# A change to a kernel

A Trainium2 kernel in raw Bass. Each change is traced through the code before it is run; then its result is given, and at the end why.

## The inputs

From the reference program:

~~~python
D_MODEL = 2048
BATCH = 1
SEQ = 256
DEPTH = 2
N_MIXERS = 2
POOL_WINDOWS = (2, 4, 8, 16)
N_POOL_GROUPS = len(POOL_WINDOWS)
POOL_GROUP = D_MODEL // N_POOL_GROUPS
RET_HEADS = 8
RET_QK_DIM = D_MODEL
RET_V_DIM = 2 * D_MODEL
RET_HEAD_QK = RET_QK_DIM // RET_HEADS
RET_HEAD_V = RET_V_DIM // RET_HEADS
RET_CHUNK = 128
ROPE_BASE = 10000.0
D_FF = 4 * D_MODEL
N_POOL_LAYERS = (DEPTH + 1) // 2
N_RET_LAYERS = DEPTH // 2
EPS = 1e-6
ADA_SCALE = 0.5
kernel_name = 'hybrid_pool_retention_adaln_trunk'
_drawn_inputs = setup_inputs
def setup_inputs(seed: int = 0) -> dict:
    key = jax.random.key(seed)
    ks = jax.random.split(key, 13)
    D = D_MODEL
    nrm = jax.random.normal
    x = nrm(ks[0], (BATCH, SEQ, D), jnp.float32)
    c = nrm(ks[1], (BATCH, D), jnp.float32)
    ada_w = nrm(ks[2], (DEPTH, 2, D, 3 * D), jnp.float32) * (ADA_SCALE * D ** -0.5)
    ada_b = nrm(ks[3], (DEPTH, 2, 3 * D), jnp.float32) * 0.02
    norm_g = 1.0 + 0.05 * nrm(ks[4], (DEPTH, 2, D), jnp.float32)
    pool_w = nrm(ks[5], (N_POOL_LAYERS, N_POOL_GROUPS, POOL_GROUP, POOL_GROUP), jnp.float32) * POOL_GROUP ** -0.5
    pool_scale = 1.0 + 0.1 * nrm(ks[6], (N_POOL_LAYERS, D), jnp.float32)
    ret_w_in = nrm(ks[7], (N_RET_LAYERS, D, 2 * RET_QK_DIM + 2 * RET_V_DIM), jnp.float32) * D ** -0.5
    ret_w_out = nrm(ks[8], (N_RET_LAYERS, RET_V_DIM, D), jnp.float32) * RET_V_DIM ** -0.5
    mlp_w1 = nrm(ks[9], (DEPTH, D, D_FF), jnp.float32) * D ** -0.5
    mlp_w2 = nrm(ks[10], (DEPTH, D_FF, D), jnp.float32) * D_FF ** -0.5
    final_g = 1.0 + 0.05 * nrm(ks[11], (D,), jnp.float32)
    return {'x': x, 'c': c, 'ada_w': ada_w, 'ada_b': ada_b, 'norm_g': norm_g,
            'pool_w': pool_w, 'pool_scale': pool_scale, 'ret_w_in': ret_w_in, 'ret_w_out': ret_w_out,
            'mlp_w1': mlp_w1, 'mlp_w2': mlp_w2, 'final_g': final_g}
def setup_inputs(seed=0):
    import zlib
    import numpy as np
    out = dict(_drawn_inputs(seed))
    spreads = {}
    factors = {}
    for name, (base, spread) in spreads.items():
        noise = np.random.default_rng([zlib.crc32(name.encode()), seed]).standard_normal(out[name].shape)
        drawn = base * np.exp(spread * noise) if base else spread * noise
        out[name] = __import__('jax').numpy.asarray(drawn.astype(out[name].dtype))
    for name, factor in factors.items():
        out[name] = (out[name] * factor).astype(out[name].dtype)
    return out
~~~

## The kernel

This version passes the check below. Parts that the changes do not touch are left out, as marked.

~~~python
from contextlib import ExitStack
import numpy as np
import concourse.bass as bass
from concourse import mybir
ALU = mybir.AluOpType
ACT = mybir.ActivationFunctionType
AX_X = mybir.AxisListType.X
F32 = mybir.dt.float32
F32R = mybir.dt.float32r
P = 128
D = 2048
S = 256
TT = S // P
KT = D // P
FF = 4 * D
NB = 512
CH = 8
CK = KT // CH
RING = 4
LEAD = RING
AW = 1024
SEG = KT * D // AW
HEADS = 8
GROUP_HEADS = 4
# ... lines 25 to 29 left out
UNIT = {
    "m1": dict(U=1, E=1, SQ=1),
    "m2": dict(U=1, E=1, XA=1),
    "q": dict(U=1, E=1, RO=1),
    "k": dict(U=1, E=1, RO=1),
    "g": dict(U=1, E=1),
# ... lines 36 to 42 stand in the diff
    def add(self, **more):
        for k, v in more.items():
            self.n[k] += v
    def unit(self, kind):
        self.add(**UNIT[kind])
    def of(self, k):
        per = self.per.get(k, 0)
        return self.n[k] if self.reg is None or per == 0 else self.reg * per + self.n[k]
    def enter(self, reg, per):
        self.reg, self.per, self.kept = reg, per, dict(self.n)
    def leave(self, trips):
        for k in self.NAMES:
            seen = self.n[k] - self.kept[k]
            assert seen <= self.per.get(k, 0), (k, seen, self.per)
            self.n[k] = self.kept[k] + trips * self.per.get(k, 0)
        self.reg, self.per = None, {}
# ... lines 59 to 65 stand in the diff
M_ROUND = dict(U=8, E=8, SQ=4, XA=4, TB=8, TL=8, SB=3)
R_ROUND = dict(U=16, E=20, XA=4, RO=4, TB=16, TL=8, SC=4, Y=4, AD=SEG, SG=1, CS=1, SB=3)
def mlp_round(plan):
    spread, what = plan
    return dict(M_ROUND, AD=sum(spread), SG=1 if what else 0, CS=1 if what == "col" else 0)
MLP_PLAN = {
# ... lines 72 to 83 left out
DVE_STEPS = {3: {1: [("probs", 0)]}, 4: {3: [("norm", 0)]}, 5: {1: [("probs", 1)], 3: [("lo", 0)]},
# ... lines 85 to 87 left out
def program(nc, x_in, c_in, ada_w, ada_b, norm_g, pool_w, pool_scale, ret_w_in, ret_w_out, mlp_w1, mlp_w2,
            final_g, ident_in, cos_in, sin_in, decay_in, rcount_in, out):
    with ExitStack() as ctx:
        def sb(name, shape, dt=F32):
            return ctx.enter_context(nc.sbuf_tensor(name, shape, dt))
        def sem(name):
            return ctx.enter_context(nc.semaphore(name))
        raw = sb("raw", [P, RING, CK, NB])
        w_hi = sb("w_hi", [P, RING, CK, NB], F32R)
# ... lines 97 to 102 stand in the diff
        a_hi = sb("a_hi", [P, KT, S], F32R)
        a_lo = sb("a_lo", [P, KT, S], F32R)
        gate = sb("gate", [P, D])
        ev = sb("ev", [P, 2, TT, NB])
        ident = sb("ident", [P, P])
        ones = sb("ones", [P, P])
        diag = sb("diag", [P, TT, P])
# ... lines 110 to 112 left out
        mod_col = sb("mod_col", [P, 8, KT])
        gain_col = sb("gain_col", [P, 4, KT])
        cond = sb("cond", [P, KT])
# ... lines 116 to 121 left out
        minus_half = sb("minus_half", [P, TT])
        y_stats = sb("y_stats", [P, TT, 6])
        y_mv = sb("y_mv", [P, TT, 2])
        y_var = sb("y_var", [P, TT])
        y_rstd = sb("y_rstd", [P, TT])
        scratch = sb("scratch", [P, 8192 + 384])
        h32 = scratch[:, 0:4096].rearrange("p (k t) -> p k t", k=KT)
        win = [scratch[:, 4096 + 1024 * i:5120 + 1024 * i].rearrange("p (k t) -> p k t", k=4) for i in range(2)]
        layer_scale = scratch[:, 6144:8192]
        hbuf = [scratch[:, 512 * i:512 * (i + 1)].rearrange("p (k t) -> p k t", k=2) for i in range(2)]
# ... lines 132 to 142 left out
        acc = [[ctx.enter_context(nc.psum_tensor(f"acc{p}{t}", [P, NB], F32)) for t in range(TT)] for p in range(2)]
        tb = [ctx.enter_context(nc.psum_tensor(f"tb{i}", [P, NB], F32)) for i in range(2)]
        mod_ps = ctx.enter_context(nc.psum_tensor("mod_ps", [P, NB], F32))
        score_ps = ctx.enter_context(nc.psum_tensor("score_ps", [P, NB], F32))
        raw_in = [sem(f"raw_in{i}") for i in range(RING)]
        ada_in = [sem(f"ada_in{i}") for i in range(RING)]
# ... lines 149 to 157 left out
        ones_set = sem("ones_set")
# ... lines 159 to 167 left out
        tr_done = sem("tr_bank_filled")
        tevac = sem("tr_bank_evacuated")
        tlo = sem("tr_bank_split")
# ... lines 171 to 179 left out
        var_done = sem("y_var_done")
        z_rstd = sem("y_rstd_done")
# ... lines 182 to 188 stand in the diff
        gate_ready = sem("gate_ready")
        gate_part = sem("gate_part")
        gain_ready = sem("gain_ready")
# ... lines 192 to 196 left out
        hhi_done = sem("h_hi_done")
        h_ready = sem("h_ready")
# ... lines 199 to 208 left out
        def _(sp):
            n = Count()
            ada_flat = ada_w.rearrange("i s d (j k) -> (i s) d j k", j=3)
            def load_chunk(c, source):
# ... lines 213 to 226 stand in the diff
                    step = next(s for s in range(CH) if count * (s + 1) // CH > j)
                    behind[min(CH - 1, step + 2)].append(a0 + j)
                for c in range(CH):
# ... lines 230 to 239 left out
            sp.wait_ge(rows_zero, 1)
            sp.dma_start(rows[0:KT, 2, :], c_in.rearrange("b (k p) -> (b k) p", p=P)).then_inc(rows_in, 16)
            sp.dma_start(rows[0:64, 1, :], norm_g.rearrange("i s (k p) -> (i s k) p", p=P)).then_inc(rows_in, 16)
            bias_rows = ada_b.rearrange("i s (j p) -> (i s) j p", p=P)
            for i in range(4):
                sp.dma_start(rows[2 * KT * i:2 * KT * (i + 1), 0, :], bias_rows[i, 0:2 * KT, :]).then_inc(rows_in, 16)
# ... lines 246 to 269 stand in the diff
                    spread, what = plan
                    kept_seg = {(0, 0): 5, (0, 3): 8, (1, 0): 11}.get((layer, first))
                    def group(g, seg):
                        for u in range(M_UNITS):
                            if u < 4:
                                source = rows_of(mlp_w1[layer], bass.ds(g * (4 * NB) + u * NB, NB))
                            else:
                                source = group_rows_of(mlp_w2[layer], g, u - 4)
                            unit(M_KINDS[u], source, seg, sum(spread[:u]), spread[u])
                    if trips == 1:
                        group(first, kept_seg)
                    else:
                        with sp.Fori(0, trips) as r:
                            n.enter(r, mlp_round(plan))
                            group(r + first, (2, r))
                        n.leave(trips)
            def retention():
                with sp.Fori(0, 2) as r:
                    n.enter(r, R_ROUND)
                    for i, kind in enumerate(R_KINDS):
# ... lines 290 to 292 left out
                        else:
                            if kind in "qk":
                                col = r * (2 * NB) + (D * (kind == "k") + pair * NB)
                            else:
                                col = r * (GROUP_HEADS * NB) + (2 * D + 2 * D * (kind == "g") +
# ... lines 298 to 309 left out
        def _(pe):
            n = Count()
            def chunk(c, lhs_hi, lhs_lo, pair, first, last):
                for j in range(CK):
                    for t in range(TT):
                        tok = slice(t * P, (t + 1) * P)
                        for i, (l, w) in enumerate(((lhs_lo, w_hi), (lhs_hi, w_lo), (lhs_hi, w_hi))):
                            mm = nc.tensor.matmul(acc[pair][t][:], l[:, CK * c + j, tok], w[:, c % RING, j, :],
# ... lines 318 to 330 left out
            def transposes(source, split):
                for b in range(2):
                    pe.wait_ge(tevac, n.of("TB") + (b - 1))
                    pe.wait_ge(tlo, n.of("TL"))
                    for j in range(2):
                        for t in range(TT):
                            m = 2 * b + j
                            tr = nc.tensor.transpose(tb[b][:, j * S + t * P:j * S + (t + 1) * P],
                                                     source(t)[:, m * P:(m + 1) * P], ident[:])
                    tr.then_inc(tr_done, 1)
                n.add(TB=2, TL=2 if split else 0)
            def mod_bank_free():
                if n.n["CS"]:
# ... lines 344 to 377 stand in the diff
            for i in range(3):
                tr = nc.tensor.transpose(tb[0][:, i * P:(i + 1) * P], rows[:, i, :], ident[:])
            tr.then_inc(setup_T, 1)
# ... lines 381 to 393 stand in the diff
                        pe.wait_ge(p_lo, gi + 1)
                        if gi >= 2:
# ... lines 396 to 416 stand in the diff
                                    transposes(lambda t: ev[:, pair, t, :], True)
                                hooks[2] = [transpose_squares]
                            if u < 4:
                                unit("m1", u % 2, hooks, (h_hi, h_lo), ready_h)
                            else:
# ... lines 422 to 428 stand in the diff
                        group()
                    else:
                        with pe.Fori(0, trips) as r:
                            n.enter(r, mlp_round(plan))
                            group()
                        n.leave(trips)
            def scores(hd):
                pe.wait_ge(tevac, n.of("TB"))
                if hd:
                    pe.wait_ge(prob_done, n.of("SC"))
                w = (hd % 2) * 2
                for part, q0 in ((0, 0), (1, P)):
                    for j in range(2):
                        mm = nc.tensor.matmul(score_ps[:, part * S:part * S + S - q0],
# ... lines 443 to 446 left out
            def weigh(pair):
                pe.wait_ge(prob_done, n.of("Y") + 1)
                pe.wait_ge(evac, n.of("E") * TT)
# ... lines 450 to 454 left out
            def transpose_rotated():
                pe.wait_ge(rot_done, n.of("RO") * TT)
                transposes(lambda t: rot[:, t, :], False)
            def transpose_z():
                pe.wait_ge(z_done, n.of("Y"))
                transposes(lambda t: ybuf[:, t, :], True)
# ... lines 461 to 467 stand in the diff
                    split0 = n.of("TL")
                    for i, kind in enumerate(R_KINDS):
                        hooks = {}
# ... lines 471 to 474 left out
                        if kind == "m2":
                            unit(kind, i % 2, hooks, (a_hi, a_lo), lambda c: pe.wait_ge(tlo, split0 + (c + 1)))
# ... lines 477 to 485 left out
        def _(act):
            n = Count()
            def hi(c, ahead=0):
                u = n.of("U") + ahead
                if c % 1 == 0:
                    act.wait_ge(raw_in[c % RING], (u * 2 + (c // RING + 1)) * 16)
                if not (n.reg is None and u * CH + c < RING):
                    act.wait_ge(w_used, u * CH + (c - RING + 1))
                nc.scalar.activation(w_hi[:, c % RING], raw[:, c % RING], ACT.Copy).then_inc(hi_ready, 1)
# ... lines 495 to 503 left out
            def evacuate(pair, func, target, counts=True):
                for t in range(TT):
                    nc.scalar.activation(target[:, t, :], acc[pair][t][:], func).then_inc(evac, 1)
                n.add(E=1)
            def evacuate_T(targets, b):
                act.wait_ge(tr_done, n.of("TB") + 1)
                nc.scalar.activation(targets, tb[b][:].rearrange("p (k t) -> p k t", k=2), ACT.Copy).then_inc(tevac, 1)
                n.add(TB=1)
            def squares(block_):
                for t in range(TT):
                    if n.reg is not None or n.of("SB"):
                        act.wait_ge(ssq_done, (n.of("SB") - 1) * TT + t + 1)
                    nc.scalar.activation(sq_junk[:, t, :], x[:, t, block_ * NB:(block_ + 1) * NB], ACT.Square,
                                         accum_out=ssq[:, t, block_:block_ + 1]).then_inc(ssq_done, 1)
# ... lines 518 to 544 stand in the diff
            load_gate_bias(0)
            act.dma_start(layer_scale, pool_scale.to_broadcast([P, D])).then_inc(scale_in, 16)
            act.wait_ge(rows_in, 16 * 6)
            nc.scalar.activation(rows[:, 2, :], rows[:, 2, :], ACT.Silu).then_inc(cond_rows, 1)
# ... lines 549 to 581 stand in the diff
                                        k = 4 * (u - 1) + 2 * b
                                        evacuate_T(a_hi[:, k:k + 2, :], b)
                                hooks[2] = [upper]
                            if u > 4:
                                def block_squares(u=u):
                                    act.wait_ge(x_added, n.of("XA") * TT)
                                    squares(u - 5)
                                hooks[2] = [block_squares]
                            ending[0] = end and u == M_UNITS - 1
                            steps(hooks)
                            unit_done()
                            if u < 4:
                                if u < 2:
                                    act.wait_ge(x_added, (n.of("XA") - (1 - u)) * TT)
                                evacuate(u % 2, ACT.Relu, ev[:, u % 2])
                                for t in range(TT):
                                    act.wait_ge(evac, (n.of("E") - 1) * TT + t + 1)
                                    nc.scalar.activation(ev[:, u % 2, t, :], ev[:, u % 2, t, :],
                                                         ACT.Square).then_inc(sq_done, 1)
                            else:
                                if u >= 6:
                                    act.wait_ge(x_added, (n.of("XA") - 1) * TT)
                                evacuate(u % 2, ACT.Copy, ev[:, u % 2])
                            n.unit(M_KINDS[u])
                            n.add(E=-1)
                    if trips == 1:
                        group(layer == 1 and first == 3)
                    else:
                        with act.Fori(0, trips) as r:
                            n.enter(r, mlp_round(plan))
                            group(False)
                        n.leave(trips)
            def between():
                act.wait_ge(x_added, n.of("XA") * TT)
                squares(3)
            def retention():
# ... lines 618 to 624 stand in the diff
                        hooks = {s: [lambda what=w, i=i: step(what, i) for w in ws]
                                 for s, ws in ACT_STEPS.get(i, {}).items()}
                        if i > 12:
                            def block_squares(i=i):
                                act.wait_ge(x_added, n.of("XA") * TT)
# ... lines 630 to 633 left out
                        if i < 2:
                            act.wait_ge(x_added, (n.of("XA") - (1 - i)) * TT)
                        elif i in (2, 8):
                            act.wait_ge(rot_done, (n.of("RO") - 1) * TT)
# ... lines 638 to 647 left out
            def step(what, i):
                if what[0] in ("q", "k"):
                    target = qT if what[0] == "q" else kT
# ... lines 651 to 676 left out
            for t in range(TT):
                nc.scalar.activation(x[:, t, :], x[:, t, :], ACT.Copy, scale=rstd[:, t:t + 1]).then_inc(xn_done, 1)
        @block.vector
        def _(dve):
            n = Count()
            def lo(c, ahead=0):
# ... lines 683 to 700 stand in the diff
                done = 0
                for s in range(CH):
                    if s < CH - LEAD:
                        lo(s + LEAD)
# ... lines 705 to 711 left out
            def columns(index):
                dve.wait_ge(col_mm, n.of("CS") + 1)
# ... lines 714 to 737 left out
            def mean_square():
# ... lines 739 to 743 left out
                nc.vector.tensor_scalar(meansq[:], ssum[:], 1.0 / D, EPS, ALU.mult, ALU.add).then_inc(ms_done, 1)
# ... lines 745 to 750 left out
            def gains():
                m = n.n["NO"]
                dve.wait_ge(col_used, 2 * (m + 1))
                nc.vector.scalar_tensor_tensor(out=gain_col[:, m, :], in0=mod_col[:, 2 * m + 1, :], scalar=1.0,
# ... lines 755 to 805 stand in the diff
            for gi, w in enumerate(WINDOWS):
                h = h32[:, 4 * gi:4 * gi + 4, :]
                cur, at, s = h, 0, 1
                at = 0
                while s < w:
# ... lines 811 to 815 left out
                    cur, at, s = dst, 1 - at, 2 * s
# ... lines 817 to 819 left out
                pool_op(nc.vector.scalar_tensor_tensor(out=p, in0=cur, scalar=1.0 / w, in1=h, op0=ALU.mult,
                                                       op1=ALU.subtract))
                own()
                pool_op(nc.vector.tensor_tensor(p[:, :, :w], cur[:, :, :w], rcount[:, :, :w], ALU.mult), 1)
                own()
# ... lines 825 to 837 stand in the diff
                dve.wait_ge(gate_ready, b + 1)
# ... lines 839 to 872 stand in the diff
                                        lower_T(4 * (u - 1) + 2 * b, b)
                                hooks[2] = [lower]
                            steps(hooks, sum(spread[:u]), spread[u], end and u == M_UNITS - 1)
                            if u >= 4:
                                if what == "now":
                                    gate_block(u - 4)
                                    dve.wait_ge(gate_ready, n.of("GB"))
                                add_block(u % 2, u - 4)
                            n.unit(M_KINDS[u])
                        n.add(SB=3)
                        if what == "col":
                            columns(bass.ds(r + 4, 1))
                    if trips == 1:
                        group(0, layer == 1 and first == 3)
                    else:
                        with dve.Fori(0, trips) as r:
                            n.enter(r, mlp_round(plan))
                            group(r, False)
                        n.leave(trips)
            def rotate(p, i):
                for t in range(TT):
                    src = ev[:, p, t, :].rearrange("p (h i) -> p h i", h=2)
# ... lines 895 to 909 left out
            def step(what, r):
                name, hd = what
# ... lines 912 to 918 left out
                elif name == "norm":
# ... lines 920 to 922 left out
                    for t in range(TT):
                        dve.wait_ge(ret_in, 48)
                        dve.wait_ge(bn_done, n.of("Y") * TT + (t + 1))
                        nc.vector.bn_aggr(y_mv[:, t, :], y_stats[:, t, :]).then_inc(mv_done, 1)
                    dve.wait_ge(mv_done, (n.of("Y") + 1) * TT)
                    nc.vector.tensor_scalar(y_var[:], y_mv[:, :, 1], EPS, None, ALU.add).then_inc(var_done, 1)
                    for t in range(TT):
                        nc.vector.scalar_tensor_tensor(out=ybuf[:, t, :], in0=ybuf[:, t, :], scalar=y_mv[:, t, 0:1],
                                                       in1=ev[:, 0, t, :], op0=ALU.subtract,
                                                       op1=ALU.mult).then_inc(z_mul, 1)
                    n.add(E=1, Y=1)
                else:
                    for b in range(2):
# ... lines 936 to 942 stand in the diff
                dve.wait_ge(ret_in, 48)
                with dve.Fori(0, 2) as r:
                    n.enter(r, R_ROUND)
                    for i, kind in enumerate(R_KINDS):
                        hooks = {s: [lambda w=w: step(w, r) for w in ws] for s, ws in DVE_STEPS.get(i, {}).items()}
# ... lines 948 to 970 left out
            for t in range(TT):
                dve.wait_ge(xn_done, t + 1)
                nc.vector.tensor_tensor(x[:, t, :], x[:, t, :], final_gain, ALU.mult).then_inc(o_ready, 1)
# ... lines 974 to 1027 stand in the diff
    ident = np.eye(P, dtype=np.float32)
    inv = np.float32(10000.0) ** (-np.arange(0, 2 * P, 2, dtype=np.float32) / np.float32(2 * P))
    ang = (np.arange(S, dtype=np.float32)[:, None] * inv[None, :]).astype(np.float64)
# ... lines 1031 to 1058 left out
~~~

## The check

Each version is built for the chip and then run in the instruction-level simulator with its race detector on. The run must end, and the outputs must be finite and agree with the reference within bounds. A version can fail by a data race, a semaphore race, a deadlock, NaN or inf, wrong values, a read of memory that it has not written, or a refusal by the build. The simulator fills memory that was never written with NaN and refuses most reads of bytes that still belong to an earlier tile.

## Change 1, to the kernel above

~~~diff
--- before.py
+++ after.py
@@ -36,7 +36,7 @@
     "v": dict(U=1, E=1),
 }
 class Count:
-    NAMES = ("U", "E", "SQ", "XA", "RO", "TB", "TL", "SC", "Y", "AD", "SG", "CS", "GB", "NO", "HT", "SB")
+    NAMES = ("U", "E", "SQ", "XA", "RO", "TB", "TL", "SC", "Y", "AD", "AP", "SG", "CS", "GB", "NO", "HT", "SB")
     def __init__(self):
         self.n = {k: 0 for k in self.NAMES}
         self.reg, self.per = None, {}
@@ -59,7 +59,7 @@
 M_KINDS = ["m1"] * 4 + ["m2"] * 4
 PAIR = ["q", "k", "g", "v", "g", "v"]
 R_KINDS = PAIR * 2 + ["m2"] * 4
-ADA_GATE_NOW = ([8, 6, 6, 6, 6, 0, 0, 0], "now")
+ADA_GATE_NOW = ([5, 5, 5, 5, 4, 4, 4, 0], "now")
 ADA_COL = ([4] * 8, "col")
 ADA_GATE_KEPT = ([5, 5, 5, 5, 4, 4, 4, 0], "kept")
 ADA_NONE = ([0] * 8, None)
@@ -97,6 +97,7 @@
         w_lo = sb("w_lo", [P, RING, CK, NB], F32R)
         ada_raw = sb("ada_raw", [P, RING, AW])
         ada_acc = sb("ada_acc", [P, D])
+        ada_row = sb("ada_row", [P, 2, NB])
         x = sb("x", [P, TT, D])
         h_hi = sb("h_hi", [P, KT, S], F32R)
         h_lo = sb("h_lo", [P, KT, S], F32R)
@@ -182,7 +183,8 @@
         z_mul = sem("z_gated")
         z_done = sem("z_scaled")
         ada_done = sem("ada_done")
-        acc_clear = sem("ada_acc_clear")
+        ada_pe = sem("ada_rows_multiplied")
+        row_ready = sem("ada_row_ready")
         col_mm = sem("col_summed")
         col_used = sem("mod_col_ready")
         gate_mm = sem("gate_summed")
@@ -213,14 +215,26 @@
                 if n.reg is not None or CH * n.of("U") + c >= RING:
                     sp.wait_ge(lo_ready, n.of("U") * CH + (c - RING + 1))
                 sp.dma_start(raw[:, c % RING], source).then_inc(raw_in[c % RING], 16)
-            def load_ada(seg, a):
-                if n.reg is not None or n.of("AD") >= RING:
+            def load_ada(seg, a, shared=False):
+                if shared:
+                    if a % 2:
+                        if n.n["AP"] >= 2:
+                            sp.wait_ge(ada_pe, n.n["AP"] - 1)
+                    elif n.n["AD"] >= 2:
+                        sp.wait_ge(ada_done, n.n["AD"] - 1)
+                elif n.reg is None and n.n["AD"] < n.n["AP"] + RING:
+                    sp.wait_ge(ada_done, n.n["AP"])
+                    sp.wait_ge(ada_pe, n.n["AP"])
+                else:
                     sp.wait_ge(ada_done, n.of("AD") - (RING - 1))
                 norm, part = (seg // 3, seg % 3) if isinstance(seg, int) else seg
-                src = ada_flat[norm, (a // 2) * P:(a // 2 + 1) * P, bass.ds(part, 1),
-                               (a % 2) * AW:(a % 2 + 1) * AW].rearrange("p j k -> p (j k)")
+                src = ada_flat[norm, (a % KT) * P:(a % KT + 1) * P, bass.ds(part, 1),
+                               (a // KT) * AW:(a // KT + 1) * AW].rearrange("p j k -> p (j k)")
                 sp.dma_start(ada_raw[:, a % RING], src).then_inc(ada_in[a % RING], 16)
-                n.add(AD=1)
+                if shared and a % 2:
+                    n.add(AP=1)
+                else:
+                    n.add(AD=1)
             def unit(kind, source, seg, a0, count):
                 behind = {c: [] for c in range(CH)}
                 for j in range(count):
@@ -246,24 +260,24 @@
             sp.dma_start(ident[:], ident_in).then_inc(const_in, 16)
             sp.dma_start(rcount[:], rcount_in).then_inc(const_in, 16)
             for a in range(RING):
-                load_ada(0, a)
+                load_ada(0, a, True)
             for t in range(TT):
                 sp.dma_start(x[:, t, :], x_in[0, t * P:(t + 1) * P, :]).then_inc(x_loaded, 16)
             for a in range(RING, SEG):
-                load_ada(0, a)
+                load_ada(0, a, True)
             for a in range(SEG):
-                load_ada(1, a)
+                load_ada(1, a, True)
             pool_rows = rows_of(pool_w.rearrange("l g c n -> (l g c) n"), slice(0, NB))
             for c in range(RING):
                 load_chunk(c, pool_rows(c))
             for a in range(SEG):
-                load_ada(2, a)
+                load_ada(2, a, True)
             for a in range(SEG):
-                load_ada(3, a)
+                load_ada(3, a, True)
                 if a % 4 == 3 and a < 16:
                     load_chunk(RING + a // 4, pool_rows(RING + a // 4))
             for a in range(SEG):
-                load_ada(4, a)
+                load_ada(4, a, True)
             n.add(U=1)
             def mlp(layer):
                 for first, trips, plan in MLP_PLAN[layer]:
@@ -344,34 +358,61 @@
                     pe.wait_ge(col_used, n.of("CS"))
                 if n.n["GB"]:
                     pe.wait_ge(gate_ready, n.of("GB"))
-            def column_sums():
+            def ada_rows(seg, a0, a1):
+                for a in range(a0 + 1, a1, 2):
+                    k = a % KT
+                    if k == 1 and n.n["AP"]:
+                        pe.wait_ge(row_ready, n.n["AP"] // CH)
+                    pe.wait_ge(ada_in[a % RING], (seg * (SEG // RING) + a // RING + 1) * 16)
+                    for j in range(2):
+                        mm = nc.tensor.matmul(score_ps[32 * j:32 * j + 1, :], cond[:, k:k + 1],
+                                              ada_raw[:, a % RING, j * NB:(j + 1) * NB], start=k == 1,
+                                              stop=k == KT - 1)
+                    mm.then_inc(ada_pe, 1)
+                    n.add(AP=1)
+            def column_sums(shared=False):
                 pe.wait_ge(ada_done, n.of("AD"))
+                if shared:
+                    pe.wait_ge(row_ready, n.n["AP"] // CH)
                 mod_bank_free()
                 for k in range(KT):
                     mm = nc.tensor.matmul(mod_ps[:, k:k + 1], ada_acc[:, k * P:(k + 1) * P], ones[:, 0:1],
-                                          start=True, stop=True)
+                                          start=True, stop=not shared)
+                    if shared:
+                        at, m = 32 * (k // 4 % 2), k % 4
+                        mm = nc.tensor.matmul(mod_ps[:, k:k + 1], ada_row[at:at + 1, k // 8, m * P:(m + 1) * P],
+                                              ones[at:at + 1, 0:1], start=False, stop=True)
                 mm.then_inc(col_mm, 1)
                 n.add(CS=1)
-            def gate_sum(b):
-                pe.wait_ge(ada_done, n.of("AD"))
+            def gate_sum(b, chunks, shared=False):
+                pe.wait_ge(ada_done, chunks)
+                if shared:
+                    pe.wait_ge(row_ready, n.n["AP"] // CH)
                 mod_bank_free()
-                nc.tensor.matmul(mod_ps[:], ones[:], ada_acc[:, b * NB:(b + 1) * NB], start=True,
-                                 stop=True).then_inc(gate_mm, 1)
+                mm = nc.tensor.matmul(mod_ps[:], ones[:], ada_acc[:, b * NB:(b + 1) * NB], start=True,
+                                      stop=not shared)
+                if shared:
+                    at = 32 * (b % 2)
+                    mm = nc.tensor.matmul(mod_ps[:], ones[at:at + 1, :], ada_row[at:at + 1, b // 2, :],
+                                          start=False, stop=True)
+                mm.then_inc(gate_mm, 1)
                 n.add(GB=1)
-            def norm():
+            def norm_fill(f):
+                if n.of("TB") >= 2:
+                    pe.wait_ge(tevac, n.of("TB") - 1)
+                if f < 2 and n.of("TL"):
+                    pe.wait_ge(tlo, n.of("TL"))
+                for j in range(2):
+                    for t in range(TT):
+                        k = 2 * f + j
+                        tr = nc.tensor.matmul(tb[f % 2][:, j * S + t * P:j * S + (t + 1) * P],
+                                              x[:, t, k * P:(k + 1) * P], diag[:, t, :], start=True, stop=True)
+                tr.then_inc(tr_done, 1)
+                n.add(TB=1)
+            def norm(banks=KT // 2):
                 pe.wait_ge(diag_ready, n.of("NO") + 1)
-                for f in range(KT // 2):
-                    if n.of("TB") >= 2:
-                        pe.wait_ge(tevac, n.of("TB") - 1)
-                    if f < 2 and n.of("TL"):
-                        pe.wait_ge(tlo, n.of("TL"))
-                    for j in range(2):
-                        for t in range(TT):
-                            k = 2 * f + j
-                            tr = nc.tensor.matmul(tb[f % 2][:, j * S + t * P:j * S + (t + 1) * P],
-                                                  x[:, t, k * P:(k + 1) * P], diag[:, t, :], start=True, stop=True)
-                    tr.then_inc(tr_done, 1)
-                    n.add(TB=1)
+                for f in range(banks):
+                    norm_fill(f)
                 n.add(NO=1)
             pe.wait_ge(const_in, 32)
             pe.wait_ge(cond_rows, 1)
@@ -381,13 +422,16 @@
             pe.wait_ge(ones_set, 1)
             pe.wait_ge(setup_col, 1)
             for seg in range(2):
-                n.add(AD=SEG)
-                column_sums()
+                ada_rows(seg, 0, SEG)
+                n.add(AD=SEG // 2)
+                column_sums(True)
             norm()
-            n.add(AD=SEG)
+            ada_rows(2, 0, SEG)
+            n.add(AD=SEG // 2)
             for b in range(4):
-                gate_sum(b)
+                gate_sum(b, n.n["AD"], True)
             for gi in range(4):
+                ada_rows(3, gi * CH, (gi + 1) * CH)
                 for c in (2 * gi, 2 * gi + 1):
                     pe.wait_ge(lo_ready, c + 1)
                     if c == 2 * gi:
@@ -396,21 +440,24 @@
                             pe.wait_ge(evac, (gi - 1) * TT)
                     chunk(c, a_hi, a_lo, gi % 2, c == 2 * gi, c == 2 * gi + 1)
             n.add(U=1, E=4)
-            n.add(AD=SEG)
-            column_sums()
-            n.add(AD=SEG)
-            column_sums()
+            n.add(AD=SEG // 2)
+            column_sums(True)
+            ada_rows(4, 0, SEG)
+            n.add(AD=SEG // 2)
+            column_sums(True)
             def ready_h(c):
                 pe.wait_ge(h_ready, n.n["HT"] - CH + c + 1)
             def mlp(layer):
-                norm()
+                norm(2)
                 n.add(HT=CH)
                 for first, trips, plan in MLP_PLAN[layer]:
                     spread, what = plan
                     def group():
-                        split0 = n.of("TL")
+                        split0, ada0 = n.of("TL"), n.of("AD")
                         for u in range(M_UNITS):
                             hooks = {}
+                            if first == 0 and u == 0:
+                                hooks = {f - 2: [lambda f=f: norm_fill(f)] for f in range(2, KT // 2)}
                             if 1 <= u <= 4:
                                 def transpose_squares(pair=(u - 1) % 2):
                                     pe.wait_ge(sq_done, n.of("SQ") * TT)
@@ -422,7 +469,7 @@
                                 unit("m2", u % 2, hooks, (a_hi, a_lo), lambda c: pe.wait_ge(tlo, split0 + (c + 1)))
                             n.add(AD=spread[u])
                             if what == "now" and u >= 4:
-                                gate_sum(u - 4)
+                                gate_sum(u - 4, ada0 + (SEG // 2 if u < 6 else SEG))
                         if what == "col":
                             column_sums()
                     if trips == 1:
@@ -461,7 +508,7 @@
             def retention():
                 norm()
                 for b in range(4):
-                    gate_sum(b)
+                    gate_sum(b, n.of("AD"))
                 n.add(HT=CH)
                 with pe.Fori(0, 2) as r:
                     n.enter(r, R_ROUND)
@@ -518,27 +565,33 @@
                 n.add(SB=1)
             def unit_done():
                 act.wait_ge(w_used, (n.of("U") + 1) * CH)
-            def norm(target_of):
+            def norm_evac(f, target):
+                act.wait_ge(tr_done, n.of("TB") + 1)
                 k0 = n.n["NO"]
-                act.wait_ge(gain_ready, k0 + 1)
-                for f in range(KT // 2):
-                    act.wait_ge(tr_done, n.of("TB") + 1)
-                    target = target_of(f)
-                    for j in range(2):
-                        k = 2 * f + j
-                        h = nc.scalar.activation(target[:, j, :], tb[f % 2][:, j * S:(j + 1) * S], ACT.Identity,
-                                                 bias=mod_col[:, 2 * k0, k:k + 1], scale=gain_col[:, k0, k:k + 1])
-                    h.then_inc(tevac, 1)
-                    n.add(TB=1)
-                n.add(NO=1)
-            def norm_by_banks():
-                h0 = n.n["HT"]
-                def target_of(f):
-                    if f >= 2:
-                        act.wait_ge(h_ready, h0 + f - 1)
-                    return hbuf[f % 2]
-                norm(target_of)
-                n.add(HT=CH)
+                for j in range(2):
+                    k = 2 * f + j
+                    h = nc.scalar.activation(target[:, j, :], tb[f % 2][:, j * S:(j + 1) * S], ACT.Identity,
+                                             bias=mod_col[:, 2 * k0, k:k + 1], scale=gain_col[:, k0, k:k + 1])
+                h.then_inc(tevac, 1)
+                n.add(TB=1)
+                if f == KT // 2 - 1:
+                    n.add(NO=1)
+            def norm_bank(f):
+                if f == 0:
+                    act.wait_ge(gain_ready, n.n["NO"] + 1)
+                if f >= 2:
+                    act.wait_ge(h_ready, n.n["HT"] + f - 1)
+                norm_evac(f, hbuf[f % 2])
+                if f == KT // 2 - 1:
+                    n.add(HT=CH)
+            def ada_rows():
+                n.add(AP=CH)
+                act.wait_ge(ada_pe, n.n["AP"])
+                half = n.n["AP"] // CH % 2 ^ 1
+                for j in range(2):
+                    row = nc.scalar.activation(ada_row[32 * j:32 * j + 1, half, :], score_ps[32 * j:32 * j + 1, :],
+                                               ACT.Copy)
+                row.then_inc(row_ready, 1)
             def load_gate_bias(seg):
                 row = ada_b.rearrange("i s k -> (i s) k")[seg:seg + 1, 2 * D:3 * D]
                 act.dma_start(gate[:], row.to_broadcast([P, D])).then_inc(bias_in, 16)
@@ -549,33 +602,49 @@
             act.wait_ge(x_loaded, 16 * TT)
             for b in range(4):
                 squares(b)
-            norm(lambda f: h32[:, 2 * f:2 * f + 2, :])
+            for half in range(4):
+                ada_rows()
+            act.wait_ge(gain_ready, 1)
+            for f in range(KT // 2):
+                norm_evac(f, h32[:, 2 * f:2 * f + 2, :])
             for c in range(LEAD):
                 hi(c)
             for gi in range(4):
                 act.wait_ge(p_ready, gi + 1)
                 nc.scalar.activation(a_hi[:, 4 * gi:4 * gi + 4, :], win[(gi + 1) % 2], ACT.Copy).then_inc(p_hi, 1)
-            for c in range(LEAD, CH):
-                hi(c)
+                if gi % 2:
+                    ada_rows()
             for gi in range(4):
+                if gi < 2:
+                    hi(LEAD + 2 * gi)
+                    hi(LEAD + 2 * gi + 1)
+                if gi == 3:
+                    ada_rows()
                 act.wait_ge(w_used, 2 * gi + 2)
                 if gi >= 2:
                     act.wait_ge(x_added, (gi - 1) * TT)
                 evacuate(gi % 2, ACT.Copy, ev[:, gi % 2])
+                if gi == 0:
+                    ada_rows()
             act.wait_ge(x_added, 4 * TT)
             n.add(XA=4)
             load_gate_bias(1)
             for b in range(4):
                 squares(b)
+            for half in range(2):
+                ada_rows()
             for c in range(LEAD):
                 hi(c, 1)
             n.add(U=1)
             def mlp(layer):
-                norm_by_banks()
+                for f in range(3):
+                    norm_bank(f)
                 for first, trips, plan in MLP_PLAN[layer]:
                     def group(end):
                         for u in range(M_UNITS):
                             hooks = {}
+                            if first == 0 and u == 0:
+                                hooks = {f - 3: [lambda f=f: norm_bank(f)] for f in range(3, KT // 2)}
                             if 1 <= u <= 4:
                                 def upper(u=u):
                                     for b in range(2):
@@ -618,7 +687,8 @@
                 act.dma_start(decay, decay_in).then_inc(ret_in, 16)
                 act.dma_start(cos, cos_in).then_inc(ret_in, 16)
                 act.dma_start(sin, sin_in).then_inc(ret_in, 16)
-                norm_by_banks()
+                for f in range(KT // 2):
+                    norm_bank(f)
                 with act.Fori(0, 2) as r:
                     n.enter(r, R_ROUND)
                     for i, kind in enumerate(R_KINDS):
@@ -683,18 +753,24 @@
                 dve.wait_ge(hi_ready, (n.of("U") + ahead) * CH + (c + 1))
                 nc.vector.tensor_tensor(w_lo[:, c % RING], raw[:, c % RING], w_hi[:, c % RING].bitcast(F32),
                                         ALU.subtract).then_inc(lo_ready, 1)
-            def ada(a):
-                if a < 2:
-                    dve.wait_ge(acc_clear, n.of("SG") + 1)
+            def ada(a, shared=False):
+                k, half = a % KT, a // KT
+                if k:
+                    dve.wait_ge(ada_done, n.of("AD"))
+                dve.wait_ge(ada_in[a % RING], (ada_round() + (a // RING + 1)) * 16)
+                part = ada_acc[:, half * AW:(half + 1) * AW]
+                if k:
+                    nc.vector.scalar_tensor_tensor(out=part, in0=ada_raw[:, a % RING], scalar=cond[:, k:k + 1],
+                                                   in1=part, op0=ALU.mult, op1=ALU.add).then_inc(ada_done, 1)
                 else:
-                    dve.wait_ge(ada_done, n.of("AD") - 1)
-                dve.wait_ge(ada_in[a % RING], (ada_round() + (a // RING + 1)) * 16)
-                part = ada_acc[:, (a % 2) * AW:(a % 2 + 1) * AW]
-                nc.vector.scalar_tensor_tensor(out=part, in0=ada_raw[:, a % RING], scalar=cond[:, a // 2:a // 2 + 1],
-                                               in1=part, op0=ALU.mult, op1=ALU.add).then_inc(ada_done, 1)
+                    nc.vector.tensor_scalar(part, ada_raw[:, a % RING], cond[:, k:k + 1], None,
+                                            ALU.mult).then_inc(ada_done, 1)
                 n.add(AD=1)
-                if a == SEG - 1:
+                if a == SEG - (2 if shared else 1):
                     n.add(SG=1)
+            def ada_even(a0, a1):
+                for a in range(a0, a1, 2):
+                    ada(a, True)
             def ada_round():
                 return n.of("SG") * (SEG // RING)
             def steps(hooks, a0, count, end=False):
@@ -755,51 +831,42 @@
                                                in1=norm_col[:, m, :], op0=ALU.add,
                                                op1=ALU.mult).then_inc(gain_ready, 1)
                 n.add(NO=1)
-            def split_h():
-                h0 = n.n["HT"]
-                def lower(f):
-                    dve.wait_ge(hhi_done, h0 + f + 1)
-                    nc.vector.tensor_tensor(h_lo[:, 2 * f:2 * f + 2, :], hbuf[f % 2],
-                                            h_hi[:, 2 * f:2 * f + 2, :].bitcast(F32),
-                                            ALU.subtract).then_inc(h_ready, 1)
-                for f in range(KT // 2):
-                    dve.wait_ge(tevac, n.of("TB") + 1)
-                    n.add(TB=1)
-                    nc.vector.tensor_copy(h_hi[:, 2 * f:2 * f + 2, :], hbuf[f % 2]).then_inc(hhi_done, 1)
-                    if f:
-                        lower(f - 1)
-                lower(KT // 2 - 1)
-                n.add(HT=CH)
+            def split_h(f):
+                own = n.n["HT"] + f + 1
+                dve.wait_ge(tevac, n.of("TB") + 1)
+                n.add(TB=1)
+                nc.vector.tensor_copy(h_hi[:, 2 * f:2 * f + 2, :], hbuf[f % 2]).then_inc(hhi_done, 1)
+                dve.wait_ge(hhi_done, own)
+                nc.vector.tensor_tensor(h_lo[:, 2 * f:2 * f + 2, :], hbuf[f % 2],
+                                        h_hi[:, 2 * f:2 * f + 2, :].bitcast(F32), ALU.subtract).then_inc(h_ready, 1)
+                if f == KT // 2 - 1:
+                    n.add(HT=CH)
             dve.wait_ge(setup_T, 1)
             nc.vector.tensor_copy(bias_col[:].rearrange("p s k -> p (s k)"), tb[0][:, 0:P])
             nc.vector.tensor_copy(norm_col[:].rearrange("p s k -> p (s k)"), tb[0][:, P:P + 4 * KT])
             nc.vector.tensor_copy(cond[:], tb[0][:, 2 * P:2 * P + KT]).then_inc(setup_col, 1)
             dve.wait_ge(setup_col, 1)
-            for a in range(8):
-                ada(a)
+            ada_even(0, 16)
             mean_square()
-            for a in range(8, 16):
-                ada(a)
+            ada_even(16, 24)
             diagonals()
-            for a in range(16, SEG):
-                ada(a)
+            ada_even(24, SEG)
             columns(slice(0, 1))
-            for a in range(SEG):
-                ada(a)
+            ada_even(0, SEG)
             columns(slice(1, 2))
             gains()
             for c in range(LEAD):
                 lo(c)
             n.add(TB=CH)
             pool_count = [0]
-            gate_chunks = iter(range(SEG))
+            gate_chunks = iter(range(0, SEG, 2))
             def pool_op(ins, behind=1):
                 ins.then_inc(pool_step, 1)
                 pool_count[0] += 1
                 for _ in range(behind):
                     a = next(gate_chunks, None)
                     if a is not None:
-                        ada(a)
+                        ada(a, True)
             def own():
                 dve.wait_ge(pool_step, pool_count[0])
             dve.wait_ge(tevac, CH)
@@ -825,13 +892,13 @@
                 nc.vector.tensor_tensor(p[:, :, :w], p[:, :, :w], h[:, :, :w], ALU.subtract).then_inc(p_ready, 1)
                 ada_next = next(gate_chunks, None)
                 if ada_next is not None:
-                    ada(ada_next)
+                    ada(ada_next, True)
                 dve.wait_ge(p_hi, gi + 1)
                 nc.vector.tensor_tensor(a_lo[:, 4 * gi:4 * gi + 4, :], p,
                                         a_hi[:, 4 * gi:4 * gi + 4, :].bitcast(F32), ALU.subtract).then_inc(p_lo, 1)
                 dve.wait_ge(p_lo, gi + 1)
             for a in gate_chunks:
-                ada(a)
+                ada(a, True)
             dve.wait_ge(scale_in, 16)
             for b in range(4):
                 gate_block(b)
@@ -839,34 +906,35 @@
                 blk = slice(b * NB, (b + 1) * NB)
                 nc.vector.tensor_tensor(gate[:, blk], gate[:, blk], layer_scale[:, blk], ALU.mult).then_inc(gate_part, 1)
             dve.wait_ge(gate_part, 4)
-            for c in range(LEAD, CH):
-                for a in range(4 * (c - LEAD), 4 * (c - LEAD) + 4):
-                    ada(a)
-                lo(c)
+            for g in range(2):
+                ada_even(CH * g, CH * (g + 1))
+                lo(LEAD + 2 * g)
+                lo(LEAD + 2 * g + 1)
             for gi in range(4):
                 add_block(gi % 2, gi)
                 n.add(E=1, XA=1)
-                for a in range(16 + 4 * gi, 20 + 4 * gi):
-                    ada(a)
+                if gi < 2:
+                    ada_even(CH * (gi + 2), CH * (gi + 3))
             columns(slice(2, 3))
             mean_square()
-            for a in range(8):
-                ada(a)
+            ada_even(0, 8)
             diagonals()
-            for a in range(8, SEG):
-                ada(a)
+            ada_even(8, SEG)
             for c in range(LEAD):
                 lo(c, 1)
             columns(slice(3, 4))
             n.add(U=1)
             def mlp(layer):
                 gains()
-                split_h()
+                for f in range(3):
+                    split_h(f)
                 for first, trips, plan in MLP_PLAN[layer]:
                     spread, what = plan
                     def group(r, end):
                         for u in range(M_UNITS):
                             hooks = {}
+                            if first == 0 and u == 0:
+                                hooks = {f - 3: [lambda f=f: split_h(f)] for f in range(3, KT // 2)}
                             if 1 <= u <= 4:
                                 def lower(u=u):
                                     for b in range(2):
@@ -936,7 +1004,8 @@
                         lower_T(4 * hd + 2 * b, b)
             def retention():
                 gains()
-                split_h()
+                for f in range(KT // 2):
+                    split_h(f)
                 for b in range(4):
                     gate_block(b)
                 dve.wait_ge(gate_ready, n.of("GB"))
@@ -974,54 +1043,21 @@
         @block.gpsimd
         def _(pool):
             n = Count()
-            def clear():
-                if n.n["GB"]:
-                    pool.wait_ge(gate_mm, n.of("GB"))
-                pool.wait_ge(col_mm, n.of("CS"))
-                nc.gpsimd.memset(ada_acc[:], 0.0).then_inc(acc_clear, 1)
             def inverse_root():
                 pool.wait_ge(ms_done, n.n["NO"] + 1)
                 nc.gpsimd.tensor_tensor(rstd[:], meansq[:], minus_half[:], ALU.pow).then_inc(rstd_done, 1)
                 n.add(NO=1)
             nc.gpsimd.memset(rows[:], 0.0).then_inc(rows_zero, 1)
-            nc.gpsimd.memset(ada_acc[:], 0.0).then_inc(acc_clear, 1)
             nc.gpsimd.memset(ones[:], 1.0).then_inc(ones_set, 1)
             nc.gpsimd.memset(minus_half[:], -0.5).then_inc(half_set, 1)
             pool.wait_ge(half_set, 1)
-            inverse_root()
-            for seg in range(2):
-                n.add(CS=1)
-                clear()
-            n.add(GB=4)
-            clear()
-            n.add(CS=1)
-            clear()
-            inverse_root()
-            n.add(CS=1)
-            clear()
-            def mlp(layer):
-                for first, trips, plan in MLP_PLAN[layer]:
-                    what = plan[1]
-                    for _ in range(trips):
-                        if what == "now":
-                            n.add(GB=4)
-                            clear()
-                        if what == "col":
-                            n.add(CS=1)
-                            clear()
+            for _ in range(3):
                 inverse_root()
-            mlp(0)
-            n.add(GB=4)
-            clear()
+            for hd in range(HEADS):
+                pool.wait_ge(var_done, hd + 1)
+                nc.gpsimd.tensor_tensor(y_rstd[:], y_var[:], minus_half[:], ALU.pow).then_inc(z_rstd, 1)
             for _ in range(2):
-                for hd in range(GROUP_HEADS):
-                    pool.wait_ge(var_done, n.of("Y") + 1)
-                    nc.gpsimd.tensor_tensor(y_rstd[:], y_var[:], minus_half[:], ALU.pow).then_inc(z_rstd, 1)
-                    n.add(Y=1)
-                n.add(CS=1)
-                clear()
-            inverse_root()
-            mlp(1)
+                inverse_root()
 _INS = ["x", "c", "ada_w", "ada_b", "norm_g", "pool_w", "pool_scale", "ret_w_in", "ret_w_out", "mlp_w1", "mlp_w2",
         "final_g"]
 def tables():
~~~

### Trace

1. The hunks, in order:
- `NAMES` gains the counter `AP`.
- `ADA_GATE_NOW` spread becomes 5,5,5,5,4,4,4,0 (sum 32).
- New SBUF tensor `ada_row`, `[P, 2, NB]` fp32.
- `acc_clear` removed; `ada_pe` and `row_ready` added.
- SP `load_ada`: even chunks wait on `ada_done`, odd ones on `ada_pe`; chunk `a` is now row block `a % KT`, column half `a // KT`. Segments 0 to 4 are shared.
- PE: `ada_rows` accumulates odd chunks in `score_ps` partitions 0 and 32; `column_sums` and `gate_sum` add a K=1 matmul from `ada_row` into `mod_ps`; `norm` is split into `norm_fill` hooks.
- ACT: `norm_evac` and `norm_bank`; `ada_rows` copies `score_ps` to `ada_row`; `hi` calls are reordered.
- DVE: `ada` overwrites at k=0; even chunks only while shared; `split_h` per bank.
- Pool: `clear` and the `ada_acc` memsets are removed.

2. Does `ada_row` fit in SBUF? The Trainium skill, "SBUF — State Buffer", gives 224 KiB active per partition less a 16 KiB DMA-descriptor scratch, about 208 KiB: 229376 − 16384 = 212992 bytes. With CK = 2, the printed tensors of the passing version take these bytes per partition:
- `raw`, `w_hi`, `w_lo`: 4·2·512·4 = 16384 each, 49152.
- `ada_raw` 16384, total 65536; `ada_acc` 8192, total 73728.
- `x` 2·2048·4 = 16384, total 90112. Its `TT × D` shape is printed.
- `h_hi`, `h_lo`, `a_hi`, `a_lo`: 16·256·4 = 16384 each, total 155648.
- `gate` 8192, `ev` 2·2·512·4 = 8192, total 172032.
- `ident` 512, `ones` 512, `diag` 1024, total 174080.
- `mod_col` 512, `gain_col` 256, `cond` 64, total 174912.
- `minus_half` 8, `y_stats` 48, `y_mv` 16, `y_var` 8, `y_rstd` 8, total 175000.
- `scratch` 8576·4 = 34304, total 209304.

Against that figure about 3,700 bytes are left, and the declarations in lines 110 to 112 and 116 to 121 (left out) are not yet counted. `ada_row` needs 2·512·4 = 4096 bytes on every partition, although only partitions 0 and 32 are used. The diff frees no tensor. The printed tensors alone come to 209304 + 4096 = 213400, which is 408 bytes over 212992. The unprinted declarations can only add to that. `scratch` is allocated last of the printed tensors and would find no room.

3. Is a slot of `ada_raw` reloaded before its reader is done? Slots 1 and 3 belong to PE while shared. At a=5, AP=2, `sp.wait_ge(ada_pe, n.n["AP"] - 1)` waits for 1, the matmuls of a=1, same slot. At a=4, AD=2 waits `ada_done` ≥ 1, which is a=0. At a=31, AP=15 waits 14, which is a=27. After five segments AD = AP = 80. The next four loads wait both semaphores for 80; from AD=84 the wait is 81, the chunk four back. Each reuse is covered. The `ada_in` targets hold too: 8 loads per slot per segment, and DVE counts `SG` at a=30.

4. Are the `score_ps` groups sound? The two groups sit at partitions 0 and 32 of one bank. The Trainium skill, "PSUM — Partial Sum Buffer", states that groups in different quadrants of a bank are independent and that column tiles may share a bank. `start=k == 1` fires at a=1 and a=17, `stop` at k=15. At a=17, AP=8, PE waits `row_ready` ≥ 1, raised by ACT's second copy, before overwriting. ACT waits `ada_pe` ≥ 8 first, and PE is then held at that wait, so the two engines alternate on the bank.

5. Are the `ada_row` indices right, and written before being read? `half = AP // CH % 2 ^ 1` gives 0 at AP=8 and 1 at AP=16. Partition 32j, half h, holds columns h·1024 + j·512 onward. In `column_sums`, k=5 gives at=32, m=1, half 0, columns 640 to 767, equal to k·128. k=15 gives at=32, m=3, half 1, columns 1920 onward. PE waits `row_ready` ≥ 2 for segment 0, so both rows exist. ACT rewrites half 0 after `ada_pe` ≥ 24; those matmuls follow the column sums, and matmuls complete in program order. Each column's `start=True` is followed at once by its own accumulating matmul, so no open group loses its bits.

6. Do the K=1 matmuls collide in `mod_ps`? The same PSUM page warns that writes from different row tiles of one tiling mode into one bank × quadrant collide. Here a row-0 write (k=3) and a row-32 write (k=4) always have a full 128-row matmul between them. For a full-array write next to a row-tile write the Trainium skill does not say. This stays a possible conflict, and only at run time.

7. What replaced `acc_clear`? The removed waits were `col_mm` and `gate_mm` before the memset. Now `tensor_scalar` at k=0 writes each half first, so nothing unwritten is read. After a column segment, DVE's `columns` runs `dve.wait_ge(col_mm, n.of("CS") + 1)` before the next a=0. After a gate segment, `gate_block` precedes it; its body is left out. Chained adds wait `ada_done` ≥ AD, the previous chunk. In the "now" group, `gate_sum` at u=4 needs 16 chunks, of which 20 are done by u=3; at u=6 it needs 32, reached at u=6.

8. Can the pooling phase lock? ACT's `ada_rows` after gi=1 waits `ada_pe` ≥ 40, chunk a=15 of segment 2. That needs DVE through a=10, six even chunks, before its wait on `p_hi` ≥ 3. The printed lines issue three chunks per window, so windows 0 to 2 supply at least nine. The copy after gi=3 follows the last `p_hi` increment, and DVE drains the rest. In segment 3, ACT's copy after evacuation 0 waits 56 (a=15), which PE reaches at the start of gi=1; `row_ready` = 7 then releases a=17. The copy at gi=3 waits 64; loading a=30 needs DVE's a=26, which follows `add_block` 1 and evacuation 1, both earlier on ACT. No cycle appears. ACT makes 4 + 2 + 2 + 2 = 10 copies against AP = 80.

9. The norm hooks: PE fills banks 0 and 1 up front and f=2 at hook 0, waiting `tevac` for bank f−2. ACT's `norm_bank(2)` runs before its steps and waits `tr_done` for that fill. Where PE's `unit` and the `steps` of ACT and DVE place their hooks is in lines left out. `split_h` orders its subtract with `dve.wait_ge(hhi_done, own)`. Pool runs 3 + 2 inverse roots, against 2 + 1 + 1 + 1 before, in the same order around the eight heads.

10. Weighing: the synchronisation traced in steps 3 to 9 closes, apart from the possible `mod_ps` conflict of step 6 and the unprinted hook placement. The space sum of step 2 does not depend on any schedule and is met at allocation, before anything runs. It rests on the 212992-byte budget, which the passing version's printed total sits just under. The forecast is that the build refuses the kernel for lack of SBUF space.

Verdict before the run: the build refuses it (chance of passing: 22 in 100).

### Result

The version failed with a data race.

~~~text
PsumBankConflict: PSUM bank conflict (core 0): PE WRITE(mod_ps) and the earlier PE WRITE(mod_ps) both use PSUM bank 6, partitions 0-31, and nothing orders them: the earlier instruction is PE instruction #43 and engine PE is only synchronized with PE instructions through #35. PSUM collision: two Tensor Engine matmuls from different row tiles (stationary operands at SBUF partitions 0 and 32, tiling mode 32x128) write the same PSUM bank quadrant (partitions 0-127 and 0-127) without ordering. The PE array runs different row tiles of one tiling mode concurrently; on trn2 this is NRT error 1004 (PSUM_COLLISION) at 4 or more fp32 columns per matmul and silently wrong sums at 1-2 columns.
Prior Instruction I-3838 :  PE Matmult out=[dt.float32@mod_ps_set+3:[[512, 128], [1, 1]]] in=[dt.float32@ones_set:[[128, 1], [1, 1]], dt.float32@ada_row_set+384:[[1024, 1], [1, 128]]] start_tensor_calc=False stop_tensor_calc=True tile_size=(32, 128) tile_position=(0, 0) 
Current Instruction I-3840 :  PE Matmult out=[dt.float32@mod_ps_set+4:[[512, 128], [1, 1]]] in=[dt.float32@ones_set+4096:[[128, 1], [1, 1]], dt.float32@ada_row_set+32768:[[1024, 1], [1, 128]]] start_tensor_calc=False stop_tensor_calc=True tile_size=(32, 128) tile_position=(32, 0) 
~~~

## Trying a fix

Step 6 names the right pair, k=3 and k=4 in `column_sums`, but takes the full matmul between them as possible protection. The message gives both K=1 writes to `mod_ps` as tile size (32, 128): the prior one at `mod_ps_set+3`, row tile 0, the current one at `mod_ps_set+4`, row tile 32. PE is synchronized with itself only through #35, and the prior write is #43. `at = 32 * (k // 4 % 2)` therefore changes row tile at k=4, 8 and 12 with no wait. A repair must put a completed-semaphore wait between the tiles. Grouping the k values by tile needs one such wait per call and no SBUF. `gate_sum` alternates tiles too, but its `gate_ready` wait in `mod_bank_free` separates the blocks; `score_ps` uses full rows.

~~~diff
--- before.py
+++ after.py
@@ -186,4 +186,5 @@
         ada_pe = sem("ada_rows_multiplied")
         row_ready = sem("ada_row_ready")
+        row_tile_done = sem("ada_row_tile_done")
         col_mm = sem("col_summed")
         col_used = sem("mod_col_ready")
@@ -376,5 +377,8 @@
                     pe.wait_ge(row_ready, n.n["AP"] // CH)
                 mod_bank_free()
-                for k in range(KT):
+                for i, k in enumerate(sorted(range(KT), key=lambda k: k // 4 % 2)):
+                    if shared and i == KT // 2:
+                        mm.then_inc(row_tile_done, 1)
+                        pe.wait_ge(row_tile_done, n.n["CS"] + 1)
                     mm = nc.tensor.matmul(mod_ps[:, k:k + 1], ada_acc[:, k * P:(k + 1) * P], ones[:, 0:1],
                                           start=True, stop=not shared)
~~~

Columns 0 to 3 and 8 to 11 finish on row tile 0 before PE passes the wait and starts row tile 32. The four shared calls have `CS` 0 to 3, so the waits are 1 to 4. Each column's start is still followed by its own K=1 matmul, and k=15 still raises `col_mm`. The cost is one semaphore. The main risk is a later fault in the norm hooks or ada loads that this stop hid. Chance of passing: 71 in 100.

The patched version passed the check.

The run confirms that the check accepts one completed-semaphore wait between the row tiles; the patched version was not run on a chip. The patch cures the fault, and the five shared segments keep their split between the engines. Each of the four shared calls, made from three printed `column_sums(True)` lines, gains one wait between its two row tiles. Unshared calls only take their columns in another order. The words "A repair must" above are too strong: the rule is also kept where all row-tile writes to a bank × quadrant come from one row tile. The lines that raise `gate_ready` are left out, so that its wait separates the blocks of `gate_sum` rests on the passing run.

## Why change 1 failed

The Trainium skill, "PSUM — Partial Sum Buffer", decides the case: different row tiles of one tiling mode may not use one bank × quadrant at once, and software must synchronise them. Before the change, `column_sums` had one full-array matmul per column, so no row tile arose. On a chip, the page and the message give silently wrong sums at 1-2 columns; whether an intervening full-array matmul prevents the overlap was not run.

The trace in hindsight. Step 6 saw the right pair, then discounted it because the writes "always have a full 128-row matmul between them". It took that neighbour as possible protection, while the rule it cited asks for software synchronisation and the loop held no semaphore before `mm.then_inc(col_mm, 1)`.

Step 2's sum recounts correctly (209304 + 4096 = 213400), but "would find no room" is false: the failing version built, and the patched version keeps `ada_row`. The 212992-byte budget was assumed binding. The printed total is 408 bytes over it, yet 15976 under the 229376 active. The SBUF page describes the 16 KiB as the SWDGE descriptor scratch, and the left-out lines build the kernel with `dynamic_dma_scratch_size=8192`, so likely it is not fully reserved here. Step 10 ranked that unverified limit first. Step 8 places `add_block` 1 on ACT; the printed call is in the DVE block, and only the evacuation is on ACT. Its finding of no cycle holds, since the patched version passed.

To carry over. When a change adds matmuls on fewer than the full 128 rows that run in different row tiles of one tiling mode and write one PSUM bank × quadrant, look at each switch of row tile for a wait that implies the earlier tile's writes are complete, directly or through another engine; a full-array matmul in between does not satisfy the check. An SBUF total between 208 and 224 KiB did not stop this build, which sets `dynamic_dma_scratch_size=8192`, so such a total is weak ground for forecasting a refusal while the size of the kernel's DMA-descriptor scratch is not known.
